# A change to a kernel

A Trainium2 kernel in raw Bass. Each change is traced through the code before it is run; then its result is given, and at the end why.

## The inputs

From the reference program:

~~~python
D_MODEL = 1024
BATCH = 1
SEQ = 512
DEPTH = 1
NSA_HEADS = 8
NSA_KV_GROUPS = 2
NSA_HPG = NSA_HEADS // NSA_KV_GROUPS
NSA_HEAD_DIM = 64
N_NSA_BRANCH = 3
CMP_LEN = 32
CMP_STRIDE = 16
CMP_HIDDEN = 128
SLC_LEN = 64
SLC_TOPK = 16
WINDOW = 512
Q_BLOCK = 128
FORCE_SCORE = 1.0e4
GLA_HEADS = 4
GLA_DK = 64
GLA_DV = 128
GLA_GATE_RANK = 16
GLA_GATE_TAU = 16.0
GLA_CHUNK = 64
ROPE_THETA = 500000.0
ROPE_DIM = NSA_HEAD_DIM // 4
D_FF = (8 * D_MODEL + 3 * 256 - 1) // (3 * 256) * 256
EPS = 1e-6
NEG_INF = -1e30
NSA_Q_COLS = NSA_HEADS * NSA_HEAD_DIM
NSA_KV_COLS = N_NSA_BRANCH * 2 * NSA_KV_GROUPS * NSA_HEAD_DIM
NSA_GATE_COLS = NSA_HEADS * N_NSA_BRANCH
GLA_QK_COLS = GLA_HEADS * GLA_DK
GLA_V_COLS = GLA_HEADS * GLA_DV
MERGE_COLS = 2 * D_MODEL
IN_COLS = NSA_Q_COLS + NSA_KV_COLS + NSA_GATE_COLS + 2 * GLA_QK_COLS + 2 * GLA_V_COLS + GLA_GATE_RANK + MERGE_COLS
DEPTH_2 = 4
N_MIXERS = 3
N_MLA_LAYERS = (DEPTH_2 + 2) // 3
N_SWA_LAYERS = (DEPTH_2 + 1) // 3
def setup_inputs(seed=0):
    out = dict(first_inputs(seed))
    for name, value in second_inputs(seed + 1).items():
        if name != "x":
            out[name + "_2"] = value
    return out
def setup_inputs(seed=0):
    import zlib
    import numpy as np
    out = dict(_drawn_inputs(seed))
    spreads = {}
    factors = {'norm_mix': 3.541,
     'cmp_pe_k': 8.0,
     'cmp_pe_v': 3.364,
     'gla_gate_b': 3.56,
     'gla_norm': 7.549,
     'norm_ffn': 4.023,
     'norm_final': 2.828,
     'mla_q_norm_2': 8.0,
     'mla_kv_norm_2': 8.0,
     'swa_sinks_2': 8.0}
    for name, (base, spread) in spreads.items():
        noise = np.random.default_rng([zlib.crc32(name.encode()), seed]).standard_normal(out[name].shape)
        drawn = base * np.exp(spread * noise) if base else spread * noise
        out[name] = jnp.asarray(drawn.astype(out[name].dtype))
    for name, factor in factors.items():
        out[name] = (out[name] * factor).astype(out[name].dtype)
    return out
~~~

## The kernel

This version passes the check below. Parts that the changes do not touch are left out, as marked.

~~~python
import numpy as np
import concourse.bass as bass
from concourse import mybir
from contextlib import ExitStack
F = mybir.dt.float32
R = mybir.dt.float32r
B16 = mybir.dt.bfloat16
I32 = mybir.dt.int32
ALU = mybir.AluOpType
ACT = mybir.ActivationFunctionType
AX = mybir.AxisListType
mult, add, sub = ALU.mult, ALU.add, ALU.subtract
T = 512
D = 1024
NT = 4
RAW_SLOTS = 3
W_SLOTS = 5
AHEAD = 3
PIECE = 1024
# ... lines 20 to 22 left out
ALL = slice(None)
LEVELS = (256, 128, 64, 32, 16, 8, 4, 2, 1)
HALVES = (slice(0, 512), slice(512, D))
TURNS = (((0, 0),), ((1, 0),), ((0, 1), (0, 3)), ((1, 1), (1, 3)), ((0, 2), (1, 2)))
PLACE = (0, 512, 1024, 896)
# ... lines 28 to 33 stand in the diff
def half(h):
    return slice(64 * (h % 2), 64 * (h % 2) + 64)
def pair(p, *ix):
    return [t[ix] for t in p]
def by_rows(w):
    return w.rearrange("(a p) n -> p a n", p=128)
def cut(src, n):
    k, per = src.shape[1], max(1, PIECE // n)
    return [(src[:, j:min(j + per, k), :], min(per, k - j)) for j in range(0, k, per)]
# ... lines 43 to 48 left out
    def next(self, *key):
        self.n += self.by
        if key and not self.counted:
            self.values[key] = self.n
        return (self.sem, self.by)
    def now(self):
        return (self.sem, self.n)
    def at(self, *key):
        return (self.sem, self.values[key] if self.counted else self.values.get(key, 0))
class Engine:
    def __init__(self, raw):
        self.raw, self.seen = raw, {}
    def wait_ge(self, *events):
        for sem, value in events:
            if value > self.seen.get(sem.name, 0):
                self.raw.wait_ge(sem, value)
                self.seen[sem.name] = value
def paced_steps(n, jobs, slots, score, value, after=lambda p: [], gates=False):
# ... lines 67 to 70 left out
        for kind, x in these:
# ... lines 72 to 106 left out
def program(nc, A, out):
    top = ExitStack()
    with top:
        names = {}
        def signal(name, by=1):
            return Signal(top.enter_context(nc.semaphore(name)), by)
        def alloc(cm, name, shape, dt=F, side="left"):
            names[name] = names.get(name, 0) + 1
            return cm.enter_context(nc.sbuf_tensor(f"{name}_{names[name]}", shape, dt, side=side))
        XT = (alloc(top, "XTh", [128, 8, T], R), alloc(top, "XTl", [128, 8, T], R))
        Wh = [alloc(top, "Wh", [128, PIECE], R) for i in range(W_SLOTS)]
        Wl = [alloc(top, "Wl", [128, PIECE], R) for i in range(W_SLOTS)]
        X = alloc(top, "X", [128, NT, D], side="right")
        Wr = [alloc(top, "Wr", [128, PIECE], side="right") for i in range(RAW_SLOTS)]
# ... lines 121 to 123 left out
        PS = [top.enter_context(nc.psum_tensor(f"PS{i}", [128, 512], F)) for i in range(8)]
        IDN = CST[:, C_ID:C_ID + 128]
        x_in = A["x"].rearrange("o (i p) d -> p (o i) d", p=128)
        def attention(cm, depth=2):
            return [alloc(cm, "P", [128, 2, 1280]) for _ in range(depth)], alloc(cm, "PT", [128, 2, 1280]), alloc(cm, "sm", [128, 24])
        def splits(cm, name, shape, **k):
            return [alloc(cm, name + "hl"[i], shape, R, **k) for i in range(2)]
# ... lines 131 to 134 left out
        with ExitStack() as cm:
            OB, OA = splits(cm, "OB", [128, 4, T]), splits(cm, "OA", [128, 4, T])
            with ExitStack() as c1:
# ... lines 138 to 141 left out
                KC, VC = alloc(c1, "KC", [128, 32]), alloc(c1, "VC", [32, 2, 64])
# ... lines 143 to 170 left out
            with ExitStack() as c1:
                MT = splits(c1, "MT", [128, 8, T])
                MG = [alloc(c1, "sg", [128, T]) for _ in range(2)]
                H1 = alloc(c1, "H", [128, 2, D])
        GV = [X[:, i // 2, HALVES[i % 2]] for i in range(NT)]
        GR = [X[:, 2 + i // 2, HALVES[i % 2]] for i in range(NT)]
        GE = [GB[:, 0, c] for c in HALVES]
        ON = GB[:, 1, :]
        def GA(f):
            return X[:, f % 4, :].rearrange("p (h d c) -> p d h c", h=2, d=2)[:, f // 4]
        def GF(f):
            return NB[f][:, :] if f < 7 else GB[:, 1, 0:T]
# ... lines 183 to 192 stand in the diff
            m_QT, m_KT = alloc(cm, "QT", [128, T]), alloc(cm, "KT", [128, T])
            QRT, KRT = alloc(cm, "QRT", [128, 8, T]), alloc(cm, "KRT", [128, T])
            m_V = alloc(cm, "V", [128, NT, D])
            with ExitStack() as c1:
                QN, KN = alloc(c1, "QN", [128, 384]), alloc(c1, "KN", [128, 256])
# ... lines 198 to 204 left out
        with ExitStack() as cm:
            s_QT, s_KT = alloc(cm, "QT", [128, 8, T]), alloc(cm, "KT", [128, 4, T])
            s_V, s_GT = alloc(cm, "V", [128, NT, 256]), alloc(cm, "GT", [128, 8, T])
            SB = [alloc(cm, "SB", [128, 2, T]) for _ in range(2)]
# ... lines 209 to 222 left out
        before = {"mix": "n0", "ffn": "mix", "mla0": "ffn", "swa": "mla0", "fox": "swa", "mla1": "fox"}
# ... lines 224 to 251 left out
        cst_in = signal("cst_in", 16)
        x_loaded, x_again = ([signal(f"{n}{i}", 16) for i in range(NT)] for n in ("x_loaded", "x_again"))
        gain_in = [signal(f"gain_in{j}", 16) for j in range(2)]
        raw_in = [signal(f"raw_in{i}", 16) for i in range(RAW_SLOTS)]
        weight_hi, weight_lo = signal("weight_hi"), signal("weight_lo")
        weight_used = signal("weight_used")
        psum_full = signal("psum_full")
        scores_full, turned_full, values_full = signal("scores_full"), signal("turned_full"), signal("values_full")
        by_act, by_dve = signal("by_act"), signal("by_dve")
# ... lines 261 to 273 stand in the diff
            e = Engine(raw)
            pe = raw
            idle, tenants = list(range(6)), {b: [] for b in range(8)}
            count = [0]
            def take(key):
                b = idle.pop(0)
                bank[key] = PS[b]
                return b
            def done(signal, *key):
                if not signal.counted:
                    due[signal, key] = min(count[0] + AHEAD + (key[:2] == ("swa", 1)), len(used) + W_SLOTS)
                return signal.next(*key)
            def give(b, *events, at=8):
                tenants[b] = events
# ... lines 288 to 298 stand in the diff
                return [t[0:p, a * n + c0:a * n + c1] for t in (Wh[i % W_SLOTS], Wl[i % W_SLOTS])]
            def mm3(o, l, r, start, stop):
                pe.matmul(o, l[0], r[1], start=start, stop=False)
                pe.matmul(o, l[1], r[0], start=False, stop=False)
                return pe.matmul(o, l[0], r[0], start=False, stop=stop)
            def columns(src):
                srcs = src if isinstance(src, list) else [(src, 0)]
                n = max(x[1] + x[0].shape[2] for x in srcs)
                return weight(srcs, n), n, srcs[0][0].shape[1]
            def proj_T(key, src, rhs, ready, *readers):
                i, n, kts = columns(src)
                b = take(key)
                e.wait_ge(weight_lo.at(i), *free(b), *ready)
                for a in range(kts):
                    ins = mm3(PS[b][0:n, :], part(i, a, n), pair(rhs, ALL, a, ALL), a == 0, a == kts - 1)
                ins.then_inc(*done(psum_full, *key))
                used[i] = psum_full.now()
                give(b, *readers)
            def first_T(s, products):
                ws = [(columns(src), take(key)) for key, src, _ in products]
                for h in range(2):
                    c = slice(256 * h, 256 * h + 256)
                    for f, (((i, n, kts), b), (key, _, _)) in enumerate(zip(ws, products)):
                        if h == 0 and f in (1, len(ws) - 1):
                            turn_tile(before[s], 2 if f == 1 else 3)
                        e.wait_ge(weight_lo.at(i), *free(b), normed(before[s], 2 * h + 1))
                        for a in range(kts):
                            ins = mm3(PS[b][0:n, c], part(i, a, n), pair(XT, ALL, a, c), a == 0, a == kts - 1)
                        if h:
                            ins.then_inc(*done(psum_full, *key))
# ... lines 329 to 331 left out
            def first_N(s, key, src, n, reader):
                bs = [take((*key, t)) for t in range(NT)]
# ... lines 334 to 337 left out
                for h in range(2):
                    for f, (i, a1, k) in enumerate(ws):
                        if h == 0 and f in (1, len(ws) - 1):
                            turn_tile(before[s], 2 if f == 1 else 3)
                        for t in (2 * h, 2 * h + 1):
                            e.wait_ge(weight_lo.at(i), *free(bs[t]), normed(before[s], t))
                            for a in range(k):
                                ins = mm3(PS[bs[t]][:, 0:n], pair(XT, ALL, a1 + a, tile(t)), part(i, a, n), a1 + a == 0, a1 + a == a0 - 1)
                            if a1 + k == a0:
                                ins.then_inc(*done(psum_full, *key, t))
                                if t == 3:
                                    used[i] = psum_full.now()
                            elif t == 3:
                                ins.then_inc(*weight_used.next())
# ... lines 352 to 366 left out
            def proj_N(key, parts, n, lhs, ready, reader):
                bs = [take((*key, t)) for t in range(NT)]
# ... lines 369 to 379 left out
            def turn_tile(s, i):
                H = rms.get(s)
                src = X[:, i, :] if H is None else H[:, i % 2, :]
# ... lines 383 to 387 left out
            def outproj(s, src, lhs, ready, norm=True, turned=True):
                bs = [[take(("y", s, i, c)) for c in range(2)] for i in range(NT)]
                kts = src.shape[1]
                tail = (4 if turned else 5) if norm else 1
                for a in range(kts - tail):
                    w = weight([(src[:, a:a + 1, :], 0)], D)
                    for i in range(NT):
                        for c in range(2):
                            e.wait_ge(weight_lo.at(w), *free(bs[i][c]), *ready(a))
                            ins = mm3(PS[bs[i][c]][:, :], pair(lhs, ALL, a, tile(i)), part(w, 0, D, 512 * c, 512 * c + 512), a == 0, False)
                    ins.then_inc(*weight_used.next())
                    used[w] = weight_used.now()
                ws = [(weight([(src[:, a:a + 1, :], 0)], D), a) for a in range(kts - tail, kts)]
                for i in range(NT):
                    if i == 0 and tail == 5:
                        for c in range(2):
                            for w, a in ws[:4]:
                                e.wait_ge(weight_lo.at(w), *free(bs[i][c]), *ready(a))
                                mm3(PS[bs[i][c]][:, :], pair(lhs, ALL, a, tile(i)), part(w, 0, D, 512 * c, 512 * c + 512), a == 0, False)
                    for c in range(2):
                        for w, a in ws[4:] if i == 0 and tail == 5 else ws:
                            e.wait_ge(weight_lo.at(w), *free(bs[i][c]), *ready(a))
                            ins = mm3(PS[bs[i][c]][:, :], pair(lhs, ALL, a, tile(i)), part(w, 0, D, 512 * c, 512 * c + 512), a == 0, a == kts - 1)
                            if i == NT - 1 and c == 1 and a < kts - 1:
                                ins.then_inc(*weight_used.next())
                                used[w] = weight_used.now()
                        ins.then_inc(*done(psum_full, "y", s, i, c))
                        give(bs[i][c], (by_dve, ("y" if s in ("ffn0", "ffn1", *rms) else "normed", s, i, c)))
                    if norm and turned and i in (1, 2):
                        turn_tile(s, i - 1)
                used[ws[-1][0]] = psum_full.at("y", s, NT - 1, 1)
            def scores(s, p, products, ready):
                bs = {(u, i): take(("score", s, p, u, i)) for i in (1, 2, 3) for u in range(2)}
# ... lines 421 to 434 left out
            def turn(s, p, Ps):
                P = Ps[p % len(Ps)]
# ... lines 437 to 467 left out
            bs = [take(("gr", t)) for t in range(NT)]
# ... lines 469 to 587 left out
            for kind, x in gla_steps:
                if kind == "job":
                    nsa_job(x)
                elif kind == "level":
                    dp, li = x
                    m = 0 if li == 0 else LEVELS[li - 1]
                    bs = [take(("gl", dp, li, hh)) for hh in range(2)]
# ... lines 595 to 616 left out
                elif kind == "sum":
                    dp = x
                    give_last()
                    bs = [take(("gs", dp, j)) for j in range(2)]
# ... lines 621 to 637 left out
                    sums = bs
# ... lines 639 to 645 left out
            P, PT, _ = n_att
            ob = [None]
            def c_turn(a):
                for u in range(2):
                    b = take(("c_turn", a, u))
                    e.wait_ge(by_dve.at("pc", a), *free(b))
                    transposes(b, [(PC[:, u, i, 0:31], 128 * i) for i in range(NT)], ("c_turn", a, u), psum_full)
                    give(b, (by_act, ("c_turn", a, u)))
            for kind, x in nsa_steps:
# ... lines 655 to 660 left out
                elif kind == "score":
                    if c == 0:
                        if a:
                            c_turn(a - 1)
                        bs = [take(("cmp", a, u)) for u in range(2)]
                        for i in range(NT):
                            for u, b in enumerate(bs):
                                e.wait_ge(*free(b), *ready)
                                ins = pe.matmul(PS[b][:, 32 * i:32 * i + 31], QR[half(u), a, tile(i)], KC[half(u), 0:31], start=True, stop=True)
                        ins.then_inc(*done(psum_full, "cmp", a))
# ... lines 671 to 677 left out
                elif kind == "value":
                    if c == 0:
                        ob[0] = take(("nsa_o", a))
                    e.wait_ge(*free(ob[0]))
# ... lines 682 to 685 left out
                    if c:
                        give(ob[0], (by_dve, ("nsa_o", a)))
            wa, wb = A["w_up_nsa"][0].rearrange("(u a p) n -> u p a n", u=2, p=64), by_rows(A["w_up_gla"][0])
            for f in range(8):
                proj_T(("ub", f), wb[:, :, tile(f)], OB, [by_dve.at("go", 1, 1)], (by_dve, ("ub", f)))
                proj_T(("ua", f), [(wa[u][:, :, tile(f)], 0, 64 * u) for u in range(2)], OA, [by_dve.at("nsa_o", 3)], (by_dve, ("ua", f)))
            outproj("mix", by_rows(A["w_out"][0]), MT, lambda a: [by_dve.at("mt", a)])
# ... lines 693 to 706 stand in the diff
                w = by_rows(A["mla_w_in_2"][li])
                P, PT, _ = m_att
                first_N(s, (s, "ca"), w[:, :, 0:336], 336, by_dve)
                proj_N((s, "cb"), cut(w[:, :, 336:672], 336), 336, XT, lambda t: [x_ready], by_dve)
                w_q = A["mla_w_q_up_2"][li].rearrange("(a p) (h c) -> p a h c", p=128, c=96)
                w_kv = A["mla_w_kv_up_2"][li].rearrange("(a p) (h c) -> p a h c", p=128, c=128)
# ... lines 713 to 725 left out
                for i in range(NT):
                    b = take((s, "ct", i))
                    e.wait_ge(by_dve.at(s, "cn", i), *free(b))
                    transposes(b, [(CN[:, i, tile(j)], 128 * j) for j in range(4)], (s, "ct", i), psum_full)
                    give(b, (by_dve, (s, "ck", i)))
                for key, c0, n, ready in (("ck1", 512, 128, "cn"), ("ckr", 672, 32, "kr")):
                    b = take((s, key))
                    e.wait_ge(by_dve.at(s, ready, 3) if ready == "cn" else by_dve.at(s, ready), *free(b))
# ... lines 734 to 739 left out
                for c in range(4):
                    b = take((s, "qt", c))
                    e.wait_ge(by_dve.at(s, "qn", 3), *free(b))
# ... lines 743 to 771 left out
            for kind, x in swa_steps:
# ... lines 773 to 781 left out
                elif kind == "score":
                    for t in range(2):
                        bs = [take(("score", s, x, u, t)) for u in range(2)]
# ... lines 785 to 803 left out
                elif kind == "value":
                    b = take((s, "o", x))
                    e.wait_ge(by_act.at("turned", s, x, 1, 0), by_dve.at("turned", s, x, 1, 1), *free(b), by_dve.at(s, "v", 3))
# ... lines 807 to 812 left out
                    ins.then_inc(*done(values_full, s, x))
# ... lines 814 to 817 left out
            P, PT, _ = f_att
# ... lines 819 to 831 left out
            for kind, x in fox_steps:
# ... lines 833 to 840 left out
                elif kind == "value":
                    b = take((s, "o", x))
                    e.wait_ge(by_dve.at(s, "v", x // 4, 3), *free(b))
# ... lines 844 to 847 left out
        def scalar(raw):
            e = Engine(raw)
            act = raw
            parts = [0]
            def weights(signal, *key):
                rounded(due[signal, key])
            def rounded(n):
# ... lines 855 to 864 stand in the diff
                e.wait_ge(signal.at(*key))
            def logs():
                act.preload_act_table_set("natural_log_exp_and_others")
            def gains(s, *rows):
                for j, r in enumerate(rows):
                    act.dma_start(GB[:, j, :], r.rearrange("(o n) -> o n", o=1).broadcast_to([128, D])).then_inc(*gain_in[j].next(s))
            def square(s, i, c, ready):
                H = H2 if s == "ffn" else rms[s]
# ... lines 873 to 877 left out
                act.activation(H[:, i % 2, HALVES[c]], X[:, i, HALVES[c]], ACT.Square, accum_out=ST[:, i, 4 + c:5 + c]).then_inc(
                    *by_act.next("square", s, i, c))
            def rsqrt(key, dst, q, v, scale=1.0):
# ... lines 881 to 883 left out
                act.activation(dst, q, ACT.Exp, scale=-0.5).then_inc(*by_act.next("rsqrt", *key))
            def turned_tile(s, i, wait=after):
                for c in range(2):
                    wait(psum_full, "xt", s, i, c)
                    ps = bank["xt", s, i, c][:, :].rearrange("p (j t) -> p j t", j=4)
                    act.copy(XT[0][:, 4 * c:4 * c + 4, tile(i)], ps).then_inc(*by_act.next("xt_hi", s, i, c))
            def new_stage(s):
                turned_tile(before[s], 3)
                e.wait_ge(normed(before[s], 3))
            def norm_tail(s):
                for i in range(NT):
# ... lines 895 to 904 left out
                    else:
                        e.wait_ge(by_dve.at("mean", s, i))
                        for c in range(2):
                            act.activation(X[:, i, HALVES[c]], bank["y", s, i, c][:, :], ACT.Square, bias=st[:, 2:3], accum_out=st[:, 4 + c:5 + c]).then_inc(
# ... lines 909 to 912 left out
            def high(dst, src, *key):
                act.copy(dst, src).then_inc(*by_act.next(*key))
            def exps(s, p, Ps, sm):
                P = Ps[p % len(Ps)]
# ... lines 917 to 925 left out
            def normalise(s, p, Ps, sm):
                P = Ps[p % len(Ps)]
# ... lines 928 to 1104 left out
            for f in range(8):
# ... lines 1106 to 1109 left out
                act.mul(MT[0][:, f, :], MG[f % 2][:, :], 0.5).then_inc(*by_act.next("mt_hi", f))
                if f >= 4:
                    act.dma_start(X[:, f - 4, :], x_in[:, f - 4, :]).then_inc(*x_again[f - 4].next("all"))
            logs()
            norm_tail("mix")
# ... lines 1115 to 1135 stand in the diff
                s = f"mla{li}"
                P, PT, sm = m_att
                n = 3 * li
                e.wait_ge(by_dve.at("normed", before[s], 3, 1))
                gains(s, A["ln_g_2"][n], A["ln_b_2"][n])
                new_stage(s)
                act.dma_start(QN[:, :], A["mla_q_norm_2"][li:li + 1, :].broadcast_to([128, 384])).then_inc(*norm_in[0].next(s))
                act.dma_start(KN[:, :], A["mla_kv_norm_2"][li:li + 1, :].broadcast_to([128, 256])).then_inc(*norm_in[1].next(s))
# ... lines 1144 to 1269 left out
        def vector(raw):
# ... lines 1271 to 1290 left out
            def rms_tile(s, i):
                st = ST[:, i, :]
                H = rms[s]
# ... lines 1294 to 1336 left out
            def residual(s, alpha, i, c, x_ready=None):
                cs = HALVES[c]
                e.wait_ge(psum_full.at("y", s, i, c), *([x_ready] if x_ready else []))
                y = bank["y", s, i, c][:, :]
                if alpha == ALPHA:
                    ve.scalar_tensor_tensor(y, X[:, i, cs], alpha, y, mult, add, accum_out=ST[:, i, c:c + 1]).then_inc(
                        *by_dve.next("y", s, i, c))
                else:
                    ve.scalar_tensor_tensor(X[:, i, cs], X[:, i, cs], alpha, y, mult, add).then_inc(*by_dve.next("y", s, i, c))
# ... lines 1346 to 1350 left out
                    (rms_tile if s in ("mix", "ffn") else layer_tile)(s, i)
                    if i == 3 and s != "mla1":
                        turned_tile(s, i - 1)
            def low(dst, src, hi, *key):
                ve.tensor_tensor(dst, src, hi.bitcast(F), sub).then_inc(*by_dve.next(*key))
            def copy(dst, src, *key):
                ve.tensor_copy(dst, src).then_inc(*by_dve.next(*key))
# ... lines 1358 to 1379 left out
            def normalise(s, p, Ps, sm, gate=None, between=lambda: None):
                P = Ps[p % len(Ps)]
# ... lines 1382 to 1386 left out
                    ve.tensor_tensor(r, r, gate, mult).then_inc(*by_dve.next("sums", s, p))
# ... lines 1388 to 1455 left out
            def nsa_job(name):
# ... lines 1457 to 1491 left out
                elif name == "co":
                    for j in range(2):
                        for g in range(2):
                            b = bank["co", j, g]
                            o, dst = ((b[64 * g:64 * g + 64, 0:31], KC[64 * g:64 * g + 64, 0:31]) if j == 0
# ... lines 1497 to 1503 left out
            def differences(dp, li):
                m = LEVELS[li]
                src = GC
                e.wait_ge(by_dve.now())
                if m >= 128:
                    src = S
# ... lines 1510 to 1588 left out
            for kind, x in nsa_steps:
# ... lines 1590 to 1593 left out
                elif kind == "score":
                    if c == 0:
# ... lines 1596 to 1598 left out
                        ve.tensor_tensor(p, p, unseen, add).then_inc(*by_dve.next())
                        e.wait_ge(by_dve.now())
                        ve.reduce_max(k[:, 0:8].rearrange("p (u i) -> p u i", u=2), p, AX.X, negate=True).then_inc(*by_dve.next())
                        e.wait_ge(by_dve.now())
                        ve.tensor_tensor(p, p, k[:, 0:8].rearrange("p (u i) -> p u i", u=2).unsqueeze(3).broadcast_to([128, 2, NT, 31]), add).then_inc(
                            *by_dve.next("pc_in", a))
                    else:
                        sums, r = (k[:, n:n + 8].rearrange("p (u i) -> p u i", u=2) for n in (8, 16))
                        e.wait_ge(by_act.at("pc", a))
                        ve.reduce_sum(sums, p, AX.X).then_inc(*by_dve.next())
# ... lines 1609 to 1614 left out
                        ve.tensor_tensor(p, p, r.unsqueeze(3).broadcast_to([128, 2, NT, 31]), mult).then_inc(*by_dve.next("pc", a))
# ... lines 1616 to 1624 left out
            for f in range(8):
# ... lines 1626 to 1628 left out
                ve.scalar_tensor_tensor(gb, gb, 1.0, bank["ub", f][:, :], add, mult).then_inc(*by_dve.next("ub", f))
                e.wait_ge(by_act.at("ga", f), psum_full.at("ua", f))
                ve.scalar_tensor_tensor(split(ga), GA(f), 1.0, split(bank["ua", f][:, :]), add, mult).then_inc(*by_dve.next("ua", f))
                e.wait_ge(by_dve.now())
                ve.tensor_tensor(ga, ga, gb, add).then_inc(*by_dve.next("merged", f))
                e.wait_ge(by_act.at("mt_hi", f), by_dve.now())
# ... lines 1635 to 1653 stand in the diff
                    e.wait_ge(psum_full.at(*key, i))
                    copy(dst(i), bank[(*key, i)][:, 0:n], *key, i)
            def mla(li):
                s = f"mla{li}"
                P, PT, sm = m_att
                turned_tile(before[s], 3)
                for k, c0 in (("ca", 0), ("cb", 336)):
                    rows(s, (s, k), lambda i: CN[:, i, c0:c0 + 336], 336)
# ... lines 1662 to 1741 left out
            def biased(x, u):
                B, m = SB[u], s_sm[u]
# ... lines 1744 to 1808 left out
            ve.tensor_tensor_scan(FZ[:, :], FT[:, :], FC[:, :], 0.0, mult, add).then_inc(*by_dve.next())
            for k in range(3):
# ... lines 1811 to 1813 left out
                for j in range(2):
                    ve.tensor_scalar(CB[j][32 * k:32 * k + 32, :], FP[:, :], CST[0:32, C_FOX + 2 * j:C_FOX + 2 * j + 1],
                                     CST[0:32, C_FOX + 2 * j + 1:C_FOX + 2 * j + 2], mult, add).then_inc(*by_dve.next())
                if k < 2:
                    ve.tensor_copy(FT[:, :], FP[:, :]).then_inc(*by_dve.next())
                    e.wait_ge(by_dve.now())
                    ve.tensor_tensor(FZ[:, :], FZ[:, :], FT[:, :], sub).then_inc(*by_dve.next())
            keys(s, "k0", 0)
            def select(x):
                if x:
                    e.wait_ge(scores_full.at(s, x - 1, 1, 3))
# ... lines 1825 to 1852 left out
                    gated(s, x)
            norm_tail(s)
            mla(1)
        def gpsimd(raw):
# ... lines 1857 to 1864 stand in the diff
                    cs = slice(m * q // parts, m * (q + 1) // parts)
                    ins = raw.tensor_tensor(l[:, cs], r[:, cs], h[:, cs].bitcast(F), sub)
                ins.then_inc(*weight_lo.next(i))
        def sync(raw):
            e = Engine(raw)
            raw.dma_start(X[:, 0, HALVES[1]], x_in[:, 0, HALVES[1]]).then_inc(*x_loaded[0].next("first"))
            raw.dma_start(CST[:, :], A["cst"][:, 0:C_GLA]).then_inc(*cst_in.next("all"))
# ... lines 1872 to 1884 stand in the diff
                    e.wait_ge(by_dve.at("normed", "mla1", i, c))
                    raw.dma_start(o_v[:, i, HALVES[c]], X[:, i, HALVES[c]]).then_inc(*stored[i].next("all"))
            for i in range(NT):
                e.wait_ge(stored[i].at("all"))
# ... lines 1889 to 1891 left out
        for s in signals:
# ... lines 1893 to 1946 left out
~~~

## The check

Each version is built for the chip and then run in the instruction-level simulator with its race detector on. The run must end, and the outputs must be finite and agree with the reference within bounds. A version can fail by a data race, a semaphore race, a deadlock, NaN or inf, wrong values, a read of memory that it has not written, or a refusal by the build. The simulator fills memory that was never written with NaN and refuses most reads of bytes that still belong to an earlier tile.

## Change 1, to the kernel above

~~~diff
--- before.py
+++ after.py
@@ -28,6 +28,7 @@
 BY_ACT = (1, 3)
 SCORES = ((0, 1, 0), (1, 1, 0), (0, 2, 0), (0, 0, 384), (1, 2, 0), (1, 0, 384), (0, 3, 0), (1, 3, 0))
 HOST, LAST = (2, 1, 2, 3), (0, 1, 0, 3)
+CHUNKS = ((0, 8), (8, 8), (16, 6))
 BANDS = [(j, i) for j in range(NT) for i in (j, j + 1) if i < NT]
 def tile(i):
     return slice(128 * i, 128 * i + 128)
@@ -183,10 +184,13 @@
         def split(x):
             return x.rearrange("p (h c) -> p h c", h=2)
         with ExitStack() as cm:
-            HT = [splits(cm, "HT", [128, 8, T]) for _ in range(2)]
-            H2 = alloc(cm, "H", [128, 2, D])
+            FS = splits(cm, "FS", [128, 7, 4, 256])
+            HT = [t.rearrange("p f q t -> p (f q t)")[:, 0:6 * T].rearrange("p (f t) -> p f t", t=T) for t in FS]
             SG = [alloc(cm, "sg", [128, T]) for _ in range(2)]
-            HF = [alloc(cm, "hf", [128, T]) for _ in range(2)]
+            HF, SF, U = (alloc(cm, n, [128, 4, 256]) for n in ("hf", "sf", "u"))
+            WO, W4 = alloc(cm, "WO", [128, 4, D]), alloc(cm, "W4", [128, 4, T])
+            W13 = [alloc(cm, "W13", [128, 2, T]) for _ in range(2)]
+            H2 = WO[:, 0:2, :]
         with ExitStack() as cm:
             CQ, CK = splits(cm, "CQ", [128, 3, T]), splits(cm, "CK", [128, 2, T])
             m_GT = alloc(cm, "GT", [128, 8, T])
@@ -261,13 +265,38 @@
         gla_in = [signal(f"gla_in{j}", 16) for j in range(4)]
         cmp_in = [signal(f"cmp_in{j}", 16) for j in range(2)]
         mask_in, sink_in, bias_in = signal("mask_in", 16), signal("sink_in", 16), signal("bias_in", 16)
+        odd_in = [signal(f"odd_in{q}", 16) for q in range(4)]
         norm_in = [signal(f"norm_in{j}", 16) for j in range(2)]
         row_zero, row_in = signal("row_zero"), signal("row_in", 16)
         stored = [signal(f"stored{i}", 16) for i in range(NT)]
-        signals = [row_zero, row_in, cst_in, *x_loaded, *x_again, *gain_in, *raw_in, weight_hi, weight_lo, weight_used, psum_full, scores_full,
+        signals = [row_zero, row_in, cst_in, *x_loaded, *x_again, *gain_in, *raw_in, *odd_in, weight_hi, weight_lo, weight_used, psum_full, scores_full,
                    turned_full, values_full, by_act, by_dve, *gla_in, *cmp_in, mask_in, sink_in, bias_in, *norm_in, *stored]
         pieces, used, bank, due = [], {}, {}, {}
         beside_scans = [0]
+        homes, ring, ringed, even, odd_loads = [], {}, [], {}, {}
+        def raw_of(i):
+            kind, c, q = homes[i]
+            if kind == "sums":
+                return W13[q % 2][:, :, :].rearrange("p a n -> p (a n)")
+            if kind == "odd":
+                return WO[:, q, :]
+            if kind == "fours":
+                return W4[:, 2 * q:2 * q + 2, :].rearrange("p a n -> p (a n)")
+            return Wr[ring[i] % RAW_SLOTS][:, :]
+        def loaded(i):
+            return raw_in[ring[i] % RAW_SLOTS].at(i)
+        def split_ready(i):
+            kind, c, q = homes[i]
+            if kind in ("even", "sums"):
+                return by_dve.at("w2" if kind == "even" else "w13", c, q)
+            if kind == "odd":
+                return odd_in[q].at(c)
+            if kind == "fours":
+                return by_dve.at("w4", c, 2 * q + 1)
+            return loaded(i)
+        def low_done(i):
+            kind, c, q = homes[i]
+            return by_dve.at("w4_lo", c, q) if kind == "fours" else weight_lo.at(i)
         def normed(s, i):
             return by_dve.at("xt", s, i, 1)
         def tensor(raw):
@@ -288,11 +317,15 @@
                 idle.insert(at, b)
             def free(b):
                 return [s.at(*key) for s, key in tenants[b]]
-            def weight(srcs, n):
+            def weight(srcs, n, home=("ring", 0, 0)):
                 i = count[0]
                 count[0] += 1
                 if i == len(pieces):
                     pieces.append((srcs, srcs[0][0].shape[2] if len(srcs) == 1 else n))
+                    homes.append(home)
+                    if home[0] in ("ring", "even"):
+                        ring[i] = len(ringed)
+                        ringed.append(i)
                 return i
             def part(i, a, n, c0=0, c1=None, p=128):
                 c1 = n if c1 is None else c1
@@ -693,14 +726,57 @@
             wg, wu, wd = by_rows(A["w_ffn_gate"][0]), by_rows(A["w_ffn_up"][0]), by_rows(A["w_ffn_down"][0])
             first_T("ffn", [((nm, f), m[:, :, tile(f)], [(reader, (nm, f))]) for f in range(2)
                             for nm, m, reader in (("fg", wg, by_act), ("fu", wu, by_dve))])
-            f0 = 0
-            for g, n in enumerate((8, 7, 7)):
+            def seven(c, f0):
+                whole, sums = [(wd[:, f0:f0 + 1, :], 0)], [(wd[:, f0:f0 + 1, :], 0)]
+                A, B, C, E = ([take(("dn", c, x, v)) for v in range(2)] for x in "ABCE")
+                def product(bs, v, w, h, j, q, start, stop):
+                    e.wait_ge(low_done(w), *free(bs[v]), by_dve.at("fs", c, q))
+                    f = [t[:, j, q, tile(v)] for t in FS]
+                    return mm3(PS[bs[v]][:, :], f, part(w, 0, D, 512 * h, 512 * h + 512), start, stop)
+                for q in range(4):
+                    w2 = weight([(wd[:, f0 + 2 * q:f0 + 2 * q + 1, :], 0)], D, ("even", c, q))
+                    even[c, q] = w2
+                    w13 = weight(sums, D, ("sums", c, q))
+                    for bs, w, h, j, x in ((A, w2, 0, 0, "A"), (B, w2, 1, 5, "B"), (C, w13, 0, 4, "C"), (E, w13, 1, 3, "E")):
+                        for v in range(2):
+                            ins = product(bs, v, w, h, j, q, q == 0, q == 3)
+                            if q == 3:
+                                ins.then_inc(*done(psum_full, "dn", c, x, v))
+                        if h:
+                            if q < 3:
+                                ins.then_inc(*weight_used.next())
+                            used[w] = weight_used.now() if q < 3 else psum_full.now()
+                for v in range(2):
+                    give(B[v], (by_dve, ("dn", c, "B", v)))
+                for q in range(4):
+                    wo = weight(whole, D, ("odd", c, q))
+                    if q % 2 == 0:
+                        w4 = weight(sums, D, ("fours", c, q // 2))
+                    for bs, w, h, j, x, read in ((A, wo, 0, 1, "A2", by_act.at("dn", c, "A", 1)), (C, wo, 1, 6, "C2", by_dve.at("dn", c, "C", 1)),
+                                                 (E, w4, q % 2, 2, "E2", by_dve.at("dn", c, "E", 1))):
+                        e.wait_ge(read)
+                        for v in range(2):
+                            ins = product(bs, v, w, h, j, q, False, q == 3)
+                            if q == 3:
+                                ins.then_inc(*done(psum_full, "dn", c, x, v))
+                        if h:
+                            if q < 3:
+                                ins.then_inc(*weight_used.next())
+                            used[w] = weight_used.now() if q < 3 else psum_full.now()
+                for bs, x in ((A, "A2"), (C, "C2"), (E, "E2")):
+                    for v in range(2):
+                        give(bs[v], (by_dve, ("dn", c, x, v)))
+            for c, (f0, n) in enumerate(CHUNKS):
                 for f in range(f0, f0 + n):
                     if f >= 2:
+                        if c < 2 and f0 + 3 <= f < f0 + 7:
+                            odd_loads[count[0]] = (c, f - f0 - 3, wd[:, 2 * f - f0 - 5:2 * f - f0 - 4, :])
                         proj_T(("fg", f), wg[:, :, tile(f)], XT, [normed("mix", 3)], (by_act, ("fg", f)))
                         proj_T(("fu", f), wu[:, :, tile(f)], XT, [normed("mix", 3)], (by_dve, ("fu", f)))
-                outproj("ffn" if g == 2 else f"ffn{g}", wd[:, f0:f0 + n, :], HT[g % 2], lambda a: [by_dve.at("ht", f0 + a)], norm=g == 2)
-                f0 += n
+                if c < 2:
+                    seven(c, f0)
+                else:
+                    outproj("ffn", wd[:, f0:f0 + n, :], HT, lambda a: [by_dve.at("ht", f0 + a)])
             def mla(li):
                 s = f"mla{li}"
                 x_ready = normed(before[s], 3)
@@ -855,10 +931,10 @@
                 while parts[0] < min(len(pieces), n):
                     i = parts[0]
                     m = pieces[i][0][0][0].shape[1] * pieces[i][1]
-                    e.wait_ge(raw_in[i % RAW_SLOTS].at(i))
+                    e.wait_ge(split_ready(i))
                     if i >= W_SLOTS:
                         e.wait_ge(used[i - W_SLOTS])
-                    act.copy(Wh[i % W_SLOTS][:, 0:m], Wr[i % RAW_SLOTS][:, 0:m]).then_inc(*weight_hi.next(i))
+                    act.copy(Wh[i % W_SLOTS][:, 0:m], raw_of(i)[:, 0:m]).then_inc(*weight_hi.next(i))
                     parts[0] += 1
             def after(signal, *key):
                 weights(signal, *key)
@@ -1115,21 +1191,27 @@
             e.wait_ge(by_dve.at("normed", "mix", 3, 1))
             gains("ffn", A["norm_final"])
             new_stage("ffn")
-            f0 = 0
-            for n in (8, 7, 7):
+            for c, (f0, n) in enumerate(CHUNKS):
                 for f in range(f0, f0 + n):
-                    s = f % 2
+                    s, q = f % 2, (f - f0) // 2
                     after(psum_full, "fg", f)
                     if f >= 2:
-                        e.wait_ge(by_dve.at("ht", f - 2))
+                        e.wait_ge(by_dve.at("fu", f - 2))
                     act.activation(SG[s][:, :], bank["fg", f][:, :], ACT.Silu).then_inc(*by_act.next("fg", f))
-                    g = (f >= 8) + (f >= 15)
-                    if g == 2:
-                        after(psum_full, "y", "ffn0", 3, 1)
                     weights(psum_full, "fu", f)
-                    e.wait_ge(by_dve.at("fu", f))
-                    high(HT[g % 2][0][:, f - f0, :], HF[s][:, :], "ht_hi", f)
-                f0 += n
+                    if c == 2:
+                        e.wait_ge(by_dve.at("fu", f))
+                        high(HT[0][:, f - f0, :], HF[:, 2 * s:2 * s + 2, :].rearrange("p a t -> p (a t)"), "ht_hi", f)
+                    elif s:
+                        e.wait_ge(by_dve.at("fu", f))
+                        high(FS[0][:, 0, q, :], HF[:, 0, :], "fs_hi", c, q)
+                        high(FS[0][:, 1:3, q, :], HF[:, 2:4, :], "fs_hi", c, q)
+                        e.wait_ge(by_dve.at("sf", c, q))
+                        high(FS[0][:, 3:7, q, :], SF[:, :, :], "fs_hi", c, q)
+                if c < 2:
+                    for v in range(2):
+                        after(psum_full, "dn", c, "A", v)
+                        act.copy(U[:, 2 * v:2 * v + 2, :].rearrange("p a t -> p (a t)"), bank["dn", c, "A", v][:, :]).then_inc(*by_act.next("dn", c, "A", v))
             logs()
             norm_tail("ffn")
             def mla(li):
@@ -1635,19 +1717,75 @@
                 ve.scalar_tensor_tensor(MT[1][:, f, :], ga, 0.5, MT[0][:, f, :].bitcast(F), mult, sub).then_inc(*by_dve.next("mt", f))
             norm_tail("mix", 1.0, lambda i: x_again[i].at("all"))
             turned_tile("mix", 3)
-            f0 = 0
-            for g, n in enumerate((8, 7, 7)):
+            def sums(c, q):
+                i = even[c, q]
+                r, o, t = raw_of(i), WO[:, q, :], W13[q % 2]
+                e.wait_ge(loaded(i), odd_in[q].at(c), by_dve.now())
+                if c or q >= 2:
+                    e.wait_ge(weight_lo.at(even[(c, q - 2) if q >= 2 else (c - 1, q + 2)] + 1))
+                ve.tensor_tensor(t[:, 0, :], r[:, HALVES[0]], r[:, HALVES[1]], add).then_inc(*by_dve.next())
+                ve.tensor_tensor(t[:, 1, :], r[:, HALVES[1]], o[:, HALVES[1]], add).then_inc(*by_dve.next("w13", c, q))
+                e.wait_ge(by_dve.now())
+                ve.tensor_tensor(r[:, HALVES[1]], t[:, 0, :], o[:, HALVES[1]], add).then_inc(*by_dve.next("w2", c, q))
+                e.wait_ge(by_dve.now())
+                ve.tensor_tensor(W4[:, q, :], r[:, HALVES[1]], o[:, HALVES[0]], add).then_inc(*by_dve.next("w4", c, q))
+            def fours(c, h):
+                i = homes.index(("fours", c, h)) if homes else 0
+                e.wait_ge(weight_hi.at(i))
+                low(Wl[i % W_SLOTS][:, :], raw_of(i), Wh[i % W_SLOTS][:, :], "w4_lo", c, h)
+            for c, (f0, n) in enumerate(CHUNKS):
                 for f in range(f0, f0 + n):
-                    s = f % 2
-                    e.wait_ge(by_act.at("fg", f), psum_full.at("fu", f))
-                    ve.tensor_tensor(HF[s][:, :], SG[s][:, :], bank["fu", f][:, :], mult).then_inc(*by_dve.next("fu", f))
-                    e.wait_ge(by_act.at("ht_hi", f))
-                    low(HT[g % 2][1][:, f - f0, :], HF[s][:, :], HT[g % 2][0][:, f - f0, :], "ht", f)
-                f0 += n
-                if g < 2:
-                    for i in range(NT):
-                        for c in range(2):
-                            residual(f"ffn{g}", 1.0, i, c)
+                    s, q = f % 2, (f - f0) // 2
+                    e.wait_ge(by_act.at("fg", f), psum_full.at("fu", f), by_dve.now())
+                    hf = HF[:, 2 * s:2 * s + 2, :].rearrange("p a t -> p (a t)")
+                    ve.tensor_tensor(hf, SG[s][:, :], bank["fu", f][:, :], mult).then_inc(*by_dve.next("fu", f))
+                    if c == 2:
+                        e.wait_ge(by_act.at("ht_hi", f))
+                        low(HT[1][:, f - f0, :], hf, HT[0][:, f - f0, :], "ht", f)
+                        continue
+                    if f == f0 + 7:
+                        sums(c, 2)
+                    if s:
+                        e.wait_ge(by_dve.now())
+                        ve.tensor_tensor(SF[:, 0:2, :], HF[:, 0:4:3, :], HF[:, 1, :].unsqueeze(1).broadcast_to([128, 2, 256]), sub).then_inc(*by_dve.next())
+                        e.wait_ge(by_dve.now())
+                        ve.scalar_tensor_tensor(SF[:, 2, :], SF[:, 1, :], -1.0, HF[:, 0, :], mult, sub).then_inc(*by_dve.next())
+                        e.wait_ge(by_dve.now())
+                        ve.scalar_tensor_tensor(SF[:, 3, :], SF[:, 2, :], -1.0, HF[:, 2, :], mult, sub).then_inc(*by_dve.next("sf", c, q))
+                        e.wait_ge(by_act.at("fs_hi", c, q))
+                        low(FS[1][:, 0, q, :], HF[:, 0, :], FS[0][:, 0, q, :], "fs", c, q)
+                        low(FS[1][:, 1:3, q, :], HF[:, 2:4, :], FS[0][:, 1:3, q, :], "fs", c, q)
+                        low(FS[1][:, 3:7, q, :], SF[:, :, :], FS[0][:, 3:7, q, :], "fs", c, q)
+                    if f == f0 + 6:
+                        sums(c, 0)
+                        sums(c, 1)
+                if c < 2:
+                    sums(c, 3)
+                    fours(c, 0)
+                    for v in range(2):
+                        u = U[:, 2 * v:2 * v + 2, :].rearrange("p a t -> p (a t)")
+                        e.wait_ge(by_act.at("dn", c, "A", v), psum_full.at("dn", c, "B", v))
+                        ve.tensor_tensor(u, u, bank["dn", c, "B", v][:, :], add).then_inc(*by_dve.next("dn", c, "B", v))
+                    for x in "CE":
+                        for v in range(2):
+                            e.wait_ge(psum_full.at("dn", c, x, v))
+                            y = X[:, v + 2, HALVES[1]]
+                            ve.tensor_tensor(y, y, bank["dn", c, x, v][:, :], sub).then_inc(*by_dve.next("dn", c, x, v))
+                    e.wait_ge(by_dve.now())
+                    for v in range(2):
+                        u = U[:, 2 * v:2 * v + 2, :].rearrange("p a t -> p (a t)")
+                        y = X[:, v + 2, HALVES[0]]
+                        ve.tensor_tensor(y, y, u, add).then_inc(*by_dve.next())
+                        y = X[:, v::2, HALVES[1]]
+                        ve.tensor_tensor(y, y, u.unsqueeze(1).broadcast_to([128, 2, 512]), sub).then_inc(*by_dve.next())
+                    fours(c, 1)
+                    e.wait_ge(by_dve.now())
+                    for x, i, h, op in (("A2", 0, 0, add), ("C2", 0, 1, sub), ("E2", 2, 0, add)):
+                        for v in range(2):
+                            e.wait_ge(psum_full.at("dn", c, x, v))
+                            y = X[:, v + i, HALVES[h]]
+                            ve.tensor_tensor(y, y, bank["dn", c, x[0], v][:, :], op).then_inc(*by_dve.next("dn", c, x, v))
+                    e.wait_ge(by_dve.now())
             norm_tail("ffn", 1.0)
             def rows(s, key, dst, n):
                 for i in range(NT):
@@ -1857,8 +1995,10 @@
             e = Engine(raw)
             raw.memset(ROW[:, HALVES[0]], 0.0).then_inc(*row_zero.next("all"))
             for i, (srcs, n) in enumerate(pieces):
+                if homes[i][0] == "fours":
+                    continue
                 m = srcs[0][0].shape[1] * n
-                r, h, l = Wr[i % RAW_SLOTS], Wh[i % W_SLOTS], Wl[i % W_SLOTS]
+                r, h, l = raw_of(i), Wh[i % W_SLOTS], Wl[i % W_SLOTS]
                 e.wait_ge(weight_hi.at(i))
                 parts = 4 if i < beside_scans[0] else 1
                 for q in range(parts):
@@ -1872,13 +2012,26 @@
             for i, (srcs, n) in enumerate(pieces):
                 if 1 <= i < NT:
                     raw.dma_start(X[:, i, :], x_in[:, i, :]).then_inc(*x_loaded[i].next("first"))
-                if i >= RAW_SLOTS:
-                    e.wait_ge(weight_lo.at(i - RAW_SLOTS))
+                if i in odd_loads:
+                    c, q, src = odd_loads[i]
+                    if c:
+                        e.wait_ge(weight_lo.at(homes.index(("odd", c - 1, q))), by_dve.at("w4", c - 1, q))
+                    else:
+                        e.wait_ge(normed("mix", 3))
+                    raw.dma_start(WO[:, q, :].unsqueeze(1), src).then_inc(*odd_in[q].next(c))
+                if i not in ring:
+                    continue
+                slot = ring[i] % RAW_SLOTS
+                if ring[i] >= RAW_SLOTS:
+                    j = ringed[ring[i] - RAW_SLOTS]
+                    e.wait_ge(weight_lo.at(j))
+                    if homes[j][0] == "even":
+                        e.wait_ge(by_dve.at("w4", *homes[j][1:]))
                 for src, c, *p0 in srcs:
                     p, a, m = src.shape
                     rows = slice(p0[0], p0[0] + p) if p0 else slice(0, 128)
-                    dst = Wr[i % RAW_SLOTS][rows, 0:a * n].rearrange("p (a n) -> p a n", n=n)[:, :, c:c + m]
-                    raw.dma_start(dst, src).then_inc(*raw_in[i % RAW_SLOTS].next(i))
+                    dst = Wr[slot][rows, 0:a * n].rearrange("p (a n) -> p a n", n=n)[:, :, c:c + m]
+                    raw.dma_start(dst, src).then_inc(*raw_in[slot].next(i))
             o_v = out.rearrange("o (i p) d -> p (o i) d", p=128)
             for i in range(NT):
                 for c in range(2):
~~~

### Trace

1. Hunks in order.
- `CHUNKS` replaces 8/7/7 by 8/8/6.
- FFN buffers: `FS` (two of [128,7,4,256]), `HT` a view of them, `HF`, `SF`, `U`, `WO`, `W4`, `W13`; `H2` is now `WO[:, 0:2, :]`.
- `odd_in` semaphores; `homes`, `ring`, `ringed`, `even`, `odd_loads`; helpers for raw source and readiness.
- `weight` records a home.
- PE: `seven` takes eight banks for A, B, C, E and accumulates a second round into A, C, E.
- ACT: split source and wait; `fs_hi` copies; `U` copies.
- DVE: `sums`, `fours`, `SF`, `fs` lows, updates of `X`.
- GpSimd skips "fours"; sync loads `WO` and renumbers raw slots.

2. Space. Printed top buffers: XT 32768, Wh and Wl 40960, X 16384, Wr 12288. New FFN scope: 57344 + 4096 + 12288 + 16384 + 8192 + 8192 = 106496 bytes. The MLA scope holds CQ 12288, CK 8192, GT 16384, QT/KT 4096, QRT/KRT 18432, V 16384 and two P with PT and sm 30816: 106592. It is larger and sits beside the same top buffers, so the FFN scope is not the peak.

3. Is the algebra right? Let A11, A21 be `HF` 0, 1 and A12, A22 be `HF` 2, 3. `SF` is A11-A21, A22-A21, -S, S-A12 with S = A11+A22-A21. Weights: t0 = B11+B12, t1 = B12+B22, T = B11+B12+B22, and `W4` = T+B21. Bank A = A11·B11, B = -S·T, C = (A22-A21)·t0, E = (A11-A21)·t1. u = A + B. The upper right gets -u - C - (S-A12)·B22 = A11·B12 + A12·B22. The lower right gets -u - C - E = A21·B12 + A22·B22. The lower left gets u + E + A22·(T+B21) = A21·B11 + A22·B21. All are correct; `v::2` gives tiles 0,2 and 1,3, as needed.

4. Weight numbers, relative to the first FFN piece: fg/fu 0 to 15; even/sums 16,17 / 18,19 / 20,21 / 22,23; then odd 24, fours 25, odd 26, odd 27, fours 28, odd 29; chunk 1 starts at 30. Ring order is 14, 15, 16, 18, 20, 22, 30. Load 22 waits for `weight_lo` of 16 and `w4` (0,0); load 30 for 18 and `w4` (0,1). Both readers of an even raw slot are covered, the in-place change included, because ACT waits for `w2`.

5. Can the splits deadlock? ACT at fu6 is due pieces below 17, so it waits for `w2` (0,0). DVE reaches `sums(0,0)` after fg6, already issued by ACT, and needs only loads. At f=7, `sums(0,2)` waits for `weight_lo` 17, split before fg7's activation. `sums(0,3)` waits for 19; ACT splits 19 at dn A, whose due is min(24+3, 22+5) = 27, before it needs 22. Piece 25 needs `w4` (0,1), already made, and used[20]. `fours(0,0)` waits for hi 25, which ACT provides there. Before fg8 the due is 34: piece 28 needs `w4` (0,3); 33 needs used[28], and PE's second round needs only pieces up to 29. No cycle.

6. Are WO, W13 and W4 overwritten early? `WO` for c=1 waits for `weight_lo` of the old odd piece and its `w4`. `W13` reuse waits for `weight_lo` of sums piece q-2. `W4` is rewritten after DVE's own `fours`, which waited for `weight_hi`, and `sums` opens with `by_dve.now()`. `H2` is written only after ffn output products, later on PE than every odd piece of chunk 1. Loads take wd 1, 3, 5, 7, then 9, 11, 13, 15. These close.

7. HF, SF and FS. ACT waits for `fu` f and `sf` before copying; DVE waits for the last `fs_hi` before lows and before the next HF write. The lows reading `SF` have no direct self wait, but ACT's `fs_hi` followed its wait for `sf`, so the chain orders them. FS reuse follows fg of the next chunk; the Trainium skill, in TensorE: Matmul & The Clock Gate, states that matmuls complete in program order.

8. PSUM. Eight banks are all idle at `seven`, as `outproj` also needed. A starts only at q=0; round two uses start False, so bits stay set. A2 waits for ACT's copy of A 1; C2 and E2 wait for DVE's reads. B goes back with its DVE reader. No collision is found.

9. DVE's updates of `X`, in printed order. After u is updated: `for x in "CE"`, inside it `for v in range(2)`:
`e.wait_ge(psum_full.at("dn", c, x, v))`
`y = X[:, v + 2, HALVES[1]]`
`ve.tensor_tensor(y, y, bank["dn", c, x, v][:, :], sub)`.
The trips are C0 on X[:,2,512:], C1 on X[:,3,512:], E0 on X[:,2,512:], E1 on X[:,3,512:]. E0 reads and rewrites exactly what C0 wrote. Is anything between them a wait on C0's completion?

10. E0's only own wait is `psum_full` dn E 0. PE raises that in round one at q=3, after waits for weights, old bank tenants and `fs` (c,3), all independent of C0. PE waits for dn C only in round two, after E. So no transitive path exists either, unlike step 7. The next `e.wait_ge(by_dve.now())` comes after the whole C/E loop.

11. Does Vector program order suffice? The Trainium skill, in VectorE: DVE Perf Modes, says the DRAIN does not make a same-engine read-after-write safe and that the compiler wants a semaphore; it also measured that one intervening op removed the stale read. Here C1 intervenes, so silicon values may well be right, yet no semaphore orders the pair. The code itself places `by_dve.now()` before u is reused, several operations after its write, and between each dependent pair in `sums` and `SF`. A race detector working on semaphore order sees C0's write and E0's read and write of one range unordered.

12. Remaining updates. The u loop touches X[v+2, low columns] and X[v::2, high columns], disjoint across trips, after a wait. A2, C2, E2 touch disjoint blocks after `by_dve.now()`, and a final wait follows. These close, leaving the C and E updates of step 9 open.

13. Weighing: algebra, slots and progress hold. The missing ordering between C and E on `X[:, v + 2, HALVES[1]]` is met in chunk 0 on every schedule. The forecast is a data race; the doubt is only whether the detector credits in-order Vector issue with an instruction between.

Verdict before the run: it fails with a data race (chance of passing: 17 in 100).

### Result

The version failed with a data race.

~~~text
RaceCondition: Single-core race (core 0)
READ(X_1) without proper synchronization with prior op WRITE(X_1) which is DVE instruction #661, but this READ is only synchronized with DVE instructions through #656.
Prior Instruction I-13856 : DVE TensorTensor wait:S[psum_full]>=184 out=[dt.float32@X_1_set+2560:[[4096, 128], [1, 512]]] in=[dt.float32@X_1_set+2560:[[4096, 128], [1, 512]], dt.float32@PS7_set:[[512, 128], [1, 512]]] op=AluOpType.subtract  update:S[by_dve]++1
Current Instruction I-13860 : DVE TensorTensor wait:S[psum_full]>=186 out=[dt.float32@X_1_set+2560:[[4096, 128], [1, 512]]] in=[dt.float32@X_1_set+2560:[[4096, 128], [1, 512]], dt.float32@PS5_set:[[512, 128], [1, 512]]] op=AluOpType.subtract  update:S[by_dve]++1
~~~

## Why change 1 failed

Another version passed the same check. Against the failing version (the hunks that bear on the fault; 3 others are left out):

~~~diff
--- before.py
+++ after.py
@@ -1768,7 +1768,7 @@
                         ve.tensor_tensor(u, u, bank["dn", c, "B", v][:, :], add).then_inc(*by_dve.next("dn", c, "B", v))
                     for x in "CE":
                         for v in range(2):
-                            e.wait_ge(psum_full.at("dn", c, x, v))
+                            e.wait_ge(psum_full.at("dn", c, x, v), by_dve.at("dn", c, "C", v) if x == "E" else by_dve.now())
                             y = X[:, v + 2, HALVES[1]]
                             ve.tensor_tensor(y, y, bank["dn", c, x, v][:, :], sub).then_inc(*by_dve.next("dn", c, x, v))
                     e.wait_ge(by_dve.now())
~~~

Both instructions touch `X_1` at offset 2560, which is 2 × 1024 + 512: `X[:, 2, HALVES[1]]`. In the loop `for x in "CE"`, I-13856 is C, v = 0 (`psum_full` 184, PS7). I-13860 is E, v = 0 (186, PS5), with C, v = 1 between. E reads and rewrites what C wrote, but its only wait is `psum_full.at("dn", c, x, v)`. PE raises that in its first round without waiting for C's subtraction.

Counting back from #661: B's two adds are 660 and 659, the `fours` low 658, `w4` 657 and `w2` 656. So #656 is `w2` of `sums(c, 3)`, awaited by DVE itself before `w4` (inferred from code order).

The deciding rule behind the message: a DVE read needs a wait or an explicit drain after a prior DVE write of the same bytes. The Trainium skill, VectorE: DVE Perf Modes, agrees that the DRAIN after every DVE op does not make such a read safe. The repair's `by_dve.at("dn", c, "C", v) if x == "E" else by_dve.now()` puts a real wait on C's subtraction ahead of E's: a cure. The 3 hunks left out are not printed; by the heading they do not bear on the fault.

Chip harm is unclear: the skill measured that one intervening DVE op removes the staleness, and C, v = 1 intervenes, but it states no guarantee.

The trace in hindsight. Steps 9 and 10 decided it: they name C, v = 0 against E, v = 0 on `X[:, v + 2, HALVES[1]]` and find no transitive path through PE, which is the reported pair. The result settles step 11's doubt: the detector does not credit in-order Vector issue with one instruction between. Among the steps that leaned on left-out lines are step 2 for the MLA attention buffers' scope and step 8 for all eight banks being idle. Step 8 judged the second accumulation round, which uses `start=False` after a stop, by the bits alone. The run ended at the race, and no run is shown with only this line changed.

To carry over. When one new loop applies several PSUM results in place to the same SBUF slice, list the slice of each trip and look for a wait on the engine's own earlier update. A wait on the matmul's semaphore does not order the two updates unless PE's waits before that matmul cover the first, directly or through other engines.
